# A change to a kernel

A Trainium2 kernel in raw Bass. Each change is traced through the code before it is run; then its result is given, and at the end why.

## The inputs

From the reference program:

~~~python
D_MODEL = 2048
BATCH = 1
SEQ = 256
DEPTH = 1
DEC_BATCH = 8
DEC_SEQ = 8
PAST_LEN = 256
PAGE_SIZE = 128
F32 = jnp.float32
N_META = 16
RMS_EPS = 1e-6
M_H = 4
M_DK = 128
M_DV = 256
M_CHUNK = 64
F_BIAS_INIT = 3.0
A_H = 8
A_DH = 128
IDX_H = 16
IDX_D = 64
TOPK_MAX = 256
Q_BLOCK = 128
REL_BUCKETS = 32
REL_MAX_DIST = 128
PEER_H = 8
PEER_DQ = 256
N_KEYS = 128
N_EXPERTS = N_KEYS * N_KEYS
PEER_TOPK = 16
PEER_BLOCK = 128
IN_SPLITS = (M_H * M_DK, M_H * M_DK, M_H * M_DV, M_H * M_DV, M_H, M_H,
             A_H * A_DH, A_H * A_DH, A_H * A_DH, IDX_H * IDX_D, IDX_D, IDX_H)
P_IN = sum(IN_SPLITS)
MIX = M_H * M_DV + A_H * A_DH
kernel_name = 'mlstm_dsa_peer_hybrid_step'
_drawn_inputs = setup_inputs
def setup_inputs(seed: int = 0) -> dict:
    key = jax.random.key(seed)
    ks = jax.random.split(key, 24)
    n_pages = PAST_LEN // PAGE_SIZE
    n_used = DEC_BATCH * n_pages
    n_pool = n_used + max(1, n_used // 4)
    def nrm(k, shape, s):
        return jax.random.normal(k, shape, F32) * s
    page_table = jax.random.permutation(ks[8], n_pool)[:n_used].reshape(DEC_BATCH, n_pages).astype(jnp.int32)
    return {
        'x_prompt': nrm(ks[0], (BATCH, SEQ, D_MODEL), 1.0),
        'x_sample': nrm(ks[1], (DEC_BATCH, DEC_SEQ, D_MODEL), 1.0),
        'cache_k': nrm(ks[2], (DEPTH, n_pool, PAGE_SIZE, A_H, A_DH), 1.0),
        'cache_v': nrm(ks[3], (DEPTH, n_pool, PAGE_SIZE, A_H, A_DH), 1.0),
        'cache_kidx': nrm(ks[4], (DEPTH, n_pool, PAGE_SIZE, IDX_D), 1.0),
        'state_C': nrm(ks[5], (DEPTH, DEC_BATCH, M_H, M_DK, M_DV), 0.1),
        'state_n': nrm(ks[6], (DEPTH, DEC_BATCH, M_H, M_DK), 0.1),
        'state_m': nrm(ks[7], (DEPTH, DEC_BATCH, M_H), 1.0),
        'page_table': page_table,
        'meta_tokens': nrm(ks[9], (N_META, D_MODEL), 1.0),
        'rel_bias': nrm(ks[10], (REL_BUCKETS, A_H), 0.5),
        'final_norm_g': 1.0 + nrm(ks[11], (D_MODEL,), 0.02),
        'norm1_g': 1.0 + nrm(ks[12], (DEPTH, D_MODEL), 0.02),
        'w_in': nrm(ks[13], (DEPTH, D_MODEL, P_IN), D_MODEL ** -0.5),
        'b_i': nrm(ks[14], (DEPTH, M_H), 0.1),
        'b_f': F_BIAS_INIT + nrm(ks[15], (DEPTH, M_H), 0.1),
        'mh_norm_g': 1.0 + nrm(ks[16], (DEPTH, M_H * M_DV), 0.02),
        'w_out': nrm(ks[17], (DEPTH, MIX, D_MODEL), MIX ** -0.5),
        'norm2_g': 1.0 + nrm(ks[18], (DEPTH, D_MODEL), 0.02),
        'peer_wq': nrm(ks[19], (DEPTH, D_MODEL, PEER_H * PEER_DQ), D_MODEL ** -0.5),
        'peer_k1': nrm(ks[20], (DEPTH, PEER_H, N_KEYS, PEER_DQ // 2), (PEER_DQ // 2) ** -0.5),
        'peer_k2': nrm(ks[21], (DEPTH, PEER_H, N_KEYS, PEER_DQ // 2), (PEER_DQ // 2) ** -0.5),
        'peer_u': nrm(ks[22], (DEPTH, N_EXPERTS, D_MODEL), D_MODEL ** -0.5),
        'peer_v': nrm(ks[23], (DEPTH, N_EXPERTS, D_MODEL), PEER_H ** -0.5),
    }
def setup_inputs(seed=0):
    import zlib
    import numpy as np
    out = dict(_drawn_inputs(seed))
    spreads = {}
    factors = {'final_norm_g': 8.423, 'b_f': 8.0, 'mh_norm_g': 3.107, 'norm2_g': 3.274}
    for name, (base, spread) in spreads.items():
        noise = np.random.default_rng([zlib.crc32(name.encode()), seed]).standard_normal(out[name].shape)
        drawn = base * np.exp(spread * noise) if base else spread * noise
        out[name] = __import__('jax').numpy.asarray(drawn.astype(out[name].dtype))
    for name, factor in factors.items():
        out[name] = (out[name] * factor).astype(out[name].dtype)
    return out
~~~

## The kernel

This version passes the check below. Parts that the changes do not touch are left out, as marked.

~~~python
from contextlib import ExitStack
import numpy as np
import concourse.bass as bass
from concourse import mybir
ALU = mybir.AluOpType
ACT = mybir.ActivationFunctionType
F32 = mybir.dt.float32
I32 = mybir.dt.int32
U32 = mybir.dt.uint32
FR = mybir.dt.float32r
AX_X = mybir.AxisListType.X
P = 128
D = 2048
KC = D // P
META, SEQ, SB, ST = 16, 256, 8, 8
TP = META + SEQ
TS = SB * ST
T = TP + TS
N = SEQ + TS
MH, DK, DV = 4, 128, 256
AH, DH = 8, 128
IH, ID = 16, 64
TOPK_P = 64
PAST, PAGE = 256, 128
TOPK_S = (PAST + ST) // 4
KS = PAST + ST
QW = AH * ST // 2
QG = AH // 2 * (QW + ST)
HS = TS // 2
NK = 128
PH, PK = 8, 16
BUCKETS = 32
EPS = 1e-6
NEG = -1.0e30
GONE = -3.0e38
C_MQ, C_MK, C_MV, C_MO = 0, 512, 1024, 2048
C_IG, C_FG = 3072, 3076
C_AQ, C_AK, C_AV, C_IQ, C_IK, C_IW = 3080, 4104, 5128, 6152, 7176, 7240
J_MQ, J_MK, J_MV, J_MO, J_AQ, J_AK, J_AV, J_IQ = 0, 4, 8, 16, 24, 32, 40, 48
NJ = 56
TILES = NJ + 2
SLOTS = [*range(J_IQ, J_IQ + 8)]
for pair in range(2):
    SLOTS += [J_MQ + 2 * pair, J_MQ + 2 * pair + 1, J_MK + 2 * pair, J_MK + 2 * pair + 1, *range(J_MV + 4 * pair, J_MV + 4 * pair + 4)]
SLOTS += [*range(J_MO, J_MO + 8), *range(J_AQ, J_IQ)]
HEAD_FIRST = 18
IX_FIRST = 34
NO_META = {*range(J_MQ, J_MQ + 4), *range(J_MO, J_MO + 8), *range(J_AQ, J_AQ + 8), *range(J_IQ, J_IQ + 8)}
NAT = [(0, 128), (128, 128), (256, 16), (TP, TS)]
XTILES = [(0, 128), (128, 128), (256, 80)]
# ... lines 51 to 56 stand in the diff
RING = KC - len(HELD)
SEEN = (META + P, TP)
SINCE = (0, 112, 240)
SCORE_AT = (0, 256, 400, 416)
SAMPLE_ORDER = (0, 4, 1, 5, 2, 6, 3, 7)
SAMPLE_BANK = {0: 0, 1: 0, 4: 1, 5: 1, 2: 2, 3: 2, 6: 3, 7: 3}
HD = 1024
HSTEPS = 6
POINTS_B = 2 * KC + 3 + 4 + 2 * KC + 1 + 8
LD = 256
SMALL_LOADS = 11
SM = 100
IROWS = MH + IH
def bucket_of(rel):
    rel = np.maximum(rel, 0)
    half = BUCKETS // 2
    nf = np.maximum(rel, 1).astype(np.float32)
    scale = np.float32(np.log(128 / half))
    large = half + (np.log(nf / np.float32(half)).astype(np.float32) / scale * np.float32(BUCKETS - half)).astype(np.int32)
    return np.where(rel < half, rel, np.minimum(large, BUCKETS - 1))
def head_row_at(h):
    return QW * (h // 2) + ST * (h % 2)
def constants():
    p = np.arange(P)
    out = {}
    out["ident"] = np.eye(P)
    out["ones"] = np.ones((P, P))
    out["iota"] = np.tile(np.arange(P), (P, 1))
    s = np.arange(TP)
    out["causal_p"] = np.stack([np.where(s[None] <= META + 128 * i + p[:, None], 0, NEG) for i in range(2)], 1).reshape(P, -1)
    t = META + np.arange(SEQ)
    out["decay_p"] = np.stack([np.where(c + p[:, None] <= t[None], 0, NEG) for c, _ in NAT[:3]], 1).reshape(P, -1)
    r = np.arange(TS)
    same = r[:, None] // ST == r[None] // ST
    out["decay_s"] = np.where(same & (r[:, None] <= r[None]), 0, NEG)
    ks = np.arange(KS)
    out["causal_s"] = np.where(ks[None] <= PAST + (r % ST)[:, None], 0, NEG)
    out["head_row"] = (np.arange(MH)[:, None, None] == np.arange(MH)[None, :, None]).repeat(P, 2).reshape(MH, -1)
    out["spread_h"] = np.arange(IROWS)[:, None] - MH == (p // ST)[None]
    out["same_t"] = (p % ST)[:, None] == np.tile(np.arange(ST), SB)[None]
    ht = np.arange(QW)
    out["pick_b"] = ((r // ST)[:, None, None] == np.arange(SB)[None, :, None]) & ((r % ST)[:, None, None] == (ht % ST)[None, None])
# ... lines 99 to 103 left out
    at, packed, col = {}, [], 0
    for name, a in out.items():
        at[name] = (col, a.shape)
# ... lines 107 to 109 left out
def plan_jobs():
# ... lines 111 to 113 left out
    early = [(key, n % 8) for n, key in enumerate(jobs)] + [(("gcols",), 4), (("bias", 0), 5), (("bias", 1), 6)] + [(("bt", h), 4 + h % 4) for h in range(AH)]
# ... lines 115 to 133 left out
    jobs = early + [(key, n % 8) for n, key in enumerate(jobs)]
# ... lines 135 to 150 left out
    order, home, turn, used = {}, {}, {}, [0] * 8
    for n, (key, b) in enumerate(jobs):
        order[key], home[key], turn[key] = n, b, used[b]
        used[b] += 1
    return order, home, turn
def build(nc, a, o, consts, const_at):
# ... lines 157 to 159 left out
    def at(name, offset, shape, dt=F32):
        return nc.alloc_sbuf_tensor_at(name, shape, dt, offset=base + offset, align_bytes=4)
    def sem(name):
        return ctx.enter_context(nc.semaphore(name))
    UV_DR = a["peer_uv"]
    ROUNDS = [PH * PK, PH * PK, PH * PK // 2]
    FIRST = [0, PH * PK, 2 * PH * PK]
    TOTAL = sum(ROUNDS)
    COLS = [P, P, TS]
    def tile_of(r):
        t = 0 if r < FIRST[1] else 1 if r < FIRST[2] else 2
        return t, r - FIRST[t]
    APART = tuple(range(3, PH * PK - 4, 4))
# ... lines 173 to 191 left out
    def tail_sync(sp, out):
# ... lines 193 to 213 left out
        def broadcast(dst, src, done):
            sp.dma_start(dst[:], bass.AP(tensor=src.tensor, offset=src.offset, ap=[[0, P], [1, D]])).then_inc(S[done], 16)
        sp.wait_ge(S["qpad_done"], SB)
        full_rows(a["w_out"][0], 0, range(1))
        sp.wait_ge(S["knew_done"], SB)
        full_rows(a["w_out"][0], 0, range(1, 3))
        take(sp, ("sL", SB - 1))
        full_rows(a["w_out"][0], 0, range(3, 6))
        xp, xs = a["x_prompt"][0], a["x_sample"].rearrange("b t d -> (b t) d")
        yp, ys = o["y_prompt"][0], o["y_sample"].rearrange("b t d -> (b t) d")
        take(sp, ("sP", SB - 1))
        full_rows(a["w_out"][0], 0, range(6, KC // 2))
        evacuated(sp, ("sT2",))
        sp.dma_start(h1[0][:], xp[0:P]).then_inc(S["xr_in"], 16)
        full_rows(a["w_out"][0], 0, range(KC // 2, KC))
        broadcast(g2, a["norm2_g"][0], "g2_in")
        full_rows(a["peer_wq"][0], 1, range(KC // 2))
        sp.dma_start(kT12[:], a["keys"].rearrange("d (n k) -> d n k", n=2 * PH)).then_inc(S["keys_in"], 16)
        full_rows(a["peer_wq"][0], 1, range(KC // 2, KC))
        take(sp, ("wq", 0, 3))
        sp.dma_start(h1[1][:], xp[P:2 * P]).then_inc(S["xr_in"], 16)
        for n in range(2):
            sp.dma_start(h1[2][TS * n:TS * n + TS, :], xs).then_inc(S["xr_in"], 16)
        weight_rows(a["w_out"][0], 2)
        weight_rows(a["peer_wq"][0], 3)
        broadcast(gf, a["final_norm_g"], "gf_in")
        for t in range(2):
            sp.wait_ge(S["y_done"], t + 1)
            out(yp[P * t:P * t + P], h1[t][:])
        for d in range(4):
            part = slice(512 * d, 512 * d + 512)
            sp.wait_ge(S["y_done"], 3 + d)
            out(ys[:, part], h1[2][0:TS, part])
    def tail_tensor(pe, open_bank, close, flip):
        def add_rows(r):
            t, j = tile_of(r)
            w = COLS[t]
            if r in APART:
                return
            if j == 0:
                if t == 0:
                    banks_idle(pe, ("pS", 0, 3), range(4, 8))
                elif t == 1:
                    banks_idle(pe, ("pS", 2, 3), range(4))
                elif t == 2:
                    pe.wait_ge(S["y_done"], 1)
            if t and j == 0:
# ... lines 261 to 267 stand in the diff
                for d in range(4):
                    pe.matmul(accs[t][d][0:w, :], ident[:, 0:w], h1[t][:, 512 * d:512 * d + 512], start=False, stop=False, skip_group_check=True)
            for d in range(4):
                mm = pe.matmul(accs[t][d][0:w, :], diag[(sums_by(r) - 1) % ND][:, 0:w], rows_in[r % NG][:, D + 512 * d:D + 512 * d + 512],
                               start=(r == 0), stop=last, skip_group_check=True)
            mm.then_inc(S["acc_done"], 1)
        def sample_turn():
            b = open_bank(("sT2",))
            evacuated(pe, ("sO",))
            for c in range(AH // 2):
                mm = flip(b[:, c * P:(c + 1) * P], outS[:, c * DH:(c + 1) * DH], P)
            close(mm)
        def query(t, q, what):
            b = open_bank((what, t, q))
            evacuated(pe, (("wq" if what == "qt" else "qt"), t, q))
            for n in range(4):
                part = slice((4 * q + n) * P, (4 * q + n + 1) * P)
                if what == "qt":
                    mm = flip(b[:, n * P:(n + 1) * P], qqn[t][:, part], P)
                else:
                    mm = pe.matmul(b[:, n * P:(n + 1) * P], x2T[t][:, 4 * q + n, :], kT12[:, 4 * q + n, :], start=True, stop=True)
            close(mm)
        def first_query(k):
            if k == KC - 4:
                query(0, 0, "qt")
            elif k == KC - 3:
                pe.wait_ge(S["keys_in"], 16)
                query(0, 0, "pS")
            elif k == KC - 2:
                query(0, 1, "qt")
        def product(part, lhs, beside):
            key = ("wo", "wq")[part % 2]
            if part < 2:
                outs = [open_bank((key, 0, d)) for d in range(4)]
                if part == 0:
                    pe.wait_ge(S["lhs_lo"], 1)
                def cell(k, d):
                    n = KC * part + k
                    pe.wait_ge(S["wk_lo"], n + 1)
                    cols = slice(512 * d, 512 * d + 512)
                    pe.matmul(outs[d][:], lh[:, k, :], wfh[n % NH][:, cols], start=(k == 0), stop=False)
                    pe.matmul(outs[d][:], ll[:, k, :], wfh[n % NH][:, cols], start=False, stop=False)
                    mm = pe.matmul(outs[d][:], lh[:, k, :], wfl[n % NF][:, cols], start=False, stop=(k == KC - 1))
# ... lines 311 to 389 left out
        while done[0] < TOTAL:
# ... lines 391 to 400 left out
    def tail_scalar(act, link):
        def exp_gate(t, h):
            act.wait_ge(S["best_done"], PH * t + h + 1)
# ... lines 404 to 414 left out
        def one_gelu(r):
            t, j = tile_of(r)
# ... lines 417 to 420 left out
            if t < 2:
                act.wait_ge(S["gate_done"], PH * t + j // PK + 1)
# ... lines 423 to 440 left out
        def project(g, beside):
            tiles = ((0,), (1, 2))[g]
            def squares_of(t, d):
                evacuated(act, ("wo", t, d))
                part = slice(512 * d, 512 * d + 512)
# ... lines 446 to 482 left out
            if g == 0:
                for n in range(KC + 2, 2 * KC):
                    weight_high(act, n)
                for q, what in ((0, "wq"), (1, "wq"), (0, "qt"), (0, "pS"), (1, "qt"), (2, "wq"), (3, "wq"),
                                (1, "pS"), (2, "qt"), (3, "qt"), (2, "pS"), (3, "pS")):
                    if what == "wq":
                        evacuate((what, 0, q), qqn[0][:, 512 * q:512 * q + 512])
                    else:
                        evacuate((what, 0, q), (x2T if what == "qt" else sc)[0][:, 4 * q:4 * q + 4, :])
                return
            else:
                for f in range(2):
                    for _ in range(KC):
                        beside()
                    if f == 0:
                        act.wait_ge(S["e_done"], PH)
                    for t in tiles:
                        for d in range(2 * f, 2 * f + 2):
                            evacuate(("wq", t, d), qqn[t][:, 512 * d:512 * d + 512])
            beside()
            for t in tiles:
                for q, what in ((0, "qt"), (1, "qt"), (0, "pS"), (2, "qt"), (1, "pS"), (3, "qt"), (2, "pS"), (3, "pS")):
                    evacuate((what, t, q), (x2T if what == "qt" else sc)[t][:, 4 * q:4 * q + 4, :])
                    if what == "pS":
                        beside()
        project(0, lambda: None)
        exp_gate(0, 0)
        point, done = [0], [0]
        gate_at = {HSTEPS * h - 1: (0, h) for h in range(1, PH)}
        for t in (1, 2):
            gate_at.update({POINTS_B + HSTEPS * (PH * (t - 1) + h) + 5: (t, h) for h in range(PH)})
        def beside():
            point[0] += 1
            while done[0] < min(rounds_by(point[0]), TOTAL):
                one_gelu(done[0])
                done[0] += 1
            if point[0] in gate_at:
                exp_gate(*gate_at[point[0]])
        project(1, beside)
        while done[0] < TOTAL:
            beside()
        nc.scalar.activation(nst[0][:, 6:7], ident[:, 0:1], ACT.Sqrt)
# ... lines 525 to 530 stand in the diff
                pool.wait_ge(S["c_rows"], 1)
            ids = expert2 if t == 2 else expert[t]
            for j in range(ROUNDS[t]):
                r = FIRST[t] + j
                if t < 2 and j % PK == 0:
                    pool.wait_ge(S["e_done"], PH * t + j // PK + 1)
# ... lines 537 to 543 stand in the diff
        def top_pair(tops, places, src):
            link(nc.vector.max(tops[:, 0:8], src))
            link(nc.vector.max_index(places[:, 0:8], tops[:, 0:8], src))
        def next_pair(tops, places, src):
            link(nc.vector.match_replace(src, tops[:, 0:8], src, GONE))
            link(nc.vector.max(tops[:, 8:16], src))
            link(nc.vector.max_index(places[:, 8:16], tops[:, 8:16], src))
        def key_of(n):
            link(nc.vector.tensor_tensor(equal[:], rows3(placef[:, n, :]), cols3(iota[:, 0:PK]), ALU.is_equal))
            link(nc.vector.tensor_tensor(equal[:], equal[:], cols3(bestf[:, n, :]), ALU.mult))
            link(nc.vector.tensor_reduce(slot[:, n, :], equal[:], AX_X, ALU.add))
        def head_step(t, h, u):
            if u < 2:
                if h % 2 == 0 and u == 0:
                    evacuated(dve, ("pS", t, h // 2))
                top_pair(best[:, u, :], besti[:, u, :], sc[t][:, 2 * h + u, :])
                next_pair(best[:, u, :], besti[:, u, :], sc[t][:, 2 * h + u, :])
            elif u == 2:
                link(nc.vector.tensor_tensor(cand[:].rearrange("p (k j) -> p k j", k=PK), rows3(best[:, 0, :]), cols3(best[:, 1, :]), ALU.add))
                link(nc.vector.tensor_copy(bestf[:], besti[:]))
                top_pair(sums, pair, cand[:])
            elif u == 3:
                next_pair(sums, pair, cand[:])
                nc.vector.tensor_tensor(gate[t][:, h, :], sums[:], sums[:, 0:1].to_broadcast([P, PK]), ALU.subtract).then_inc(S["best_done"], 1)
                link(nc.vector.tensor_scalar(place[:, 0, :], pair[:], 4, None, ALU.logical_shift_right))
                link(nc.vector.tensor_scalar(place[:, 1, :], pair[:], 15, None, ALU.bitwise_and))
                link(nc.vector.tensor_copy(placef[:], place[:]))
            elif u == 4:
# ... lines 572 to 578 stand in the diff
        def halves():
            dve.wait_ge(S["e_done"], PH * 3)
            dve.wait_ge(S["gate_done"], PH * 3)
            flat = gate[2][:].rearrange("p h k -> p (h k)")
# ... lines 583 to 589 stand in the diff
            dve.wait_ge(S["sums_sq"], t + 1)
            link(nc.vector.tensor_reduce(yst[0:w, 0:1], ssq[0:w, 0:4], AX_X, ALU.add))
            nc.vector.tensor_scalar(ssq[0:w, 0:1], yst[0:w, 0:1], 1.0 / D, EPS, ALU.mult, ALU.add).then_inc(S["sums_ms"], 1)
        def row_out(t):
            w = COLS[t]
            dve.wait_ge(S["sums_rms"], t + 1)
            link(nc.vector.reciprocal(yst[0:w, 1:2], ssq[0:w, 0:1]))
            dve.wait_ge(S["gf_in"], 16)
            for d in range(4):
                part = slice(512 * d, 512 * d + 512)
                ins = nc.vector.scalar_tensor_tensor(h1[t][0:w, part], accs[t][d][0:w, :], yst[0:w, 1:2], gf[0:w, part], ALU.mult, ALU.mult)
                if t == 2 or d == 3:
# ... lines 602 to 608 stand in the diff
            n = APART.index(r)
            dve.wait_ge(S["weight_done"], r + 1)
            if n:
                dve.wait_ge(S["apart_done"], n)
            nc.vector.scalar_tensor_tensor(h1[0][:], rows_in[r % NG][:, D:2 * D], dots[0][:, r:r + 1], h1[0][:], ALU.mult, ALU.add).then_inc(S["apart_done"], 1)
        def row_work(r):
            t, j = tile_of(r)
            if t and j == 1:
                row_mean(t - 1)
            if t and j == 2:
                row_out(t - 1)
        def project(g, beside):
            tiles = ((0,), (1, 2))[g]
            def add_input(t, d):
                part = slice(512 * d, 512 * d + 512)
                b = take(dve, ("wo", t, d))
                give(nc.vector.tensor_tensor(h1[t][:, part], h1[t][:, part], b[:], ALU.add), ("wo", t, d))
            if g == 0:
                for n in range(2, KC):
                    weight_low(dve, n)
                    if n == 5:
                        samples_twice()
            dve.wait_ge(S["xr_in"], 64 if g else 16)
            if g == 0:
                for d in range(2):
                    add_input(0, d)
                weight_low(dve, KC)
                for d in range(2, 4):
                    add_input(0, d)
            else:
                for f in range(2):
                    for _ in range(KC):
                        beside()
                    for t in tiles:
                        for d in range(2):
                            add_input(t, 2 * f + d)
            beside()
            dve.wait_ge(S["norm_sq"], g + 1)
            for t in tiles:
                link(nc.vector.tensor_reduce(nst[t][:, 5:6], nst[t][:, 0:4], AX_X, ALU.add))
                ins = nc.vector.tensor_scalar(nst[t][:, 4:5], nst[t][:, 5:6], 1.0 / D, EPS, ALU.mult, ALU.add)
            ins.then_inc(S["norm_ms"], 1)
# ... lines 651 to 653 left out
            for t in tiles:
                link(nc.vector.reciprocal(nst[t][:, 5:6], nst[t][:, 4:5]))
                for q in range(4):
                    part = slice(512 * q, 512 * q + 512)
                    nc.vector.scalar_tensor_tensor(x2n[t][:, part], h1[t][:, part], nst[t][:, 5:6], g2[:, part], ALU.mult, ALU.mult).then_inc(S["x2n_done"], 1)
# ... lines 659 to 670 left out
        def samples_twice():
            evacuated(dve, ("sT2",))
            link(nc.vector.tensor_tensor(ident2[:], ident[:, 0:TS], ident[:, TS:P], ALU.add))
# ... lines 674 to 681 left out
        left = [(0, h, u) for h in range(1, PH) for u in range(HSTEPS)]
        def beside():
            point[0] += 1
            last = min(rounds_by(point[0]), TOTAL)
# ... lines 686 to 699 left out
        for t in (1, 2):
            left += [(t, h, u) for h in range(PH) for u in range(HSTEPS)]
# ... lines 702 to 705 left out
        while done[0] < TOTAL:
# ... lines 707 to 709 left out
    with ctx:
# ... lines 711 to 715 left out
        small = 7232
# ... lines 717 to 719 left out
        xnat = at("xnat", PR, [P, 3, D])
# ... lines 721 to 727 left out
        g1 = at("g1", 8192, [P, D])
        squares = at("squares", 16384, [P, D])
# ... lines 730 to 767 left out
        bi = at("bi", small, [MH, 1])
        bf = at("bf", small + 4, [MH, 1])
        m0 = at("m0", small + 8, [MH, SB])
        pages = at("pages", small + 40, [1, SB * 2], I32)
        nrow = at("nrow", small + 104, [SB * MH, P])
        relb = at("relb", small + 616, [BUCKETS, AH])
        npr = at("npr", small + 648, [P, MH])
        nsa = at("nsa", small + 664, [P, SB * MH])
# ... lines 776 to 802 left out
        kT = [at(f"kT{s}", o_, [P, AH, KS]) for s, o_ in enumerate((NR, 113408, PR + 14528))]
        pz = at("pz", 96768, [P, 2, AH, 2 * HS - ST])
        vpage = [at(f"vpage{s}", o_, [P, 2, AH * DH]) for s, o_ in enumerate((PR + 6336, NR + 8448, PR + 22976, PR + 14528))]
# ... lines 806 to 810 left out
        scoreS = at("scoreS", 134752, [TS, KS])
        keepS = at("keepS", TS0 + 2304, [TS, KS])
        biasS = at("biasS", 133696, [P, KS])
        top8S = at("top8S", TS0 + 3360, [P, 8])
        logitS = [at(f"logitS{s}", AV + 2304 + s * 1056, [P, KS]) for s in range(2)]
        stS = at("stS", AV + 4416, [P, 4])
        outS = at("outS", 8192, [P, AH * DH // 2])
        h1 = [at(f"h1_{n}", 8192 + 8192 * n, [P, D]) for n in range(3)]
        rows_in = [at(f"rows_in{n}", 32768 + 16384 * n, [P, 2 * D]) for n in range(NG)]
        diag = [at(f"diag{n}", 98304 + 512 * n, [P, P]) for n in range(ND)]
        wk = [at(f"wk{n}", 100352 + 4096 * n, [P, HD]) for n in range(NW)]
        full_at = (88064, 62464, 70656, 100352, 108544, 116736, 78848)
        wf = [at(f"wf{n}", o_, [P, D]) for n, o_ in enumerate(full_at)]
        wfl = [at(f"wfl{n}", o_, [P, D], FR) for n, o_ in enumerate(full_at)]
        wfh = [at(f"wfh{n}", o_, [P, D], FR) for n, o_ in enumerate((29696, 54272, 46080, 37888))]
        held = [at(f"held{n}", o_, [P, D]) for n, o_ in enumerate((WR + 33024, 162560))]
        lh = at("lh", 16640, [P, KC, P], FR)
        ll = at("ll", 176384, [P, KC, P], FR)
        TK = 124928
        sums = at("sums", TK, [P, PK])
        pair = at("pair", TK + 64, [P, PK], U32)
        best = at("best", TK + 128, [P, 2, PK])
        besti = at("besti", TK + 256, [P, 2, PK], U32)
        bestf = at("bestf", TK + 384, [P, 2, PK])
        place = at("place", TK + 512, [P, 2, PK], U32)
        placef = at("placef", TK + 640, [P, 2, PK])
        slot = at("slot", TK + 768, [P, 2, PK])
        cand = at("cand", TK + 896, [P, PK * PK])
        equal = at("equal", TK + 1920, [P, PK, PK])
        gsum = [at(f"gsum{n}", TK + 2944 + 32 * n, [P, PH]) for n in range(3)]
        ssq = at("ssq", TK + 3040, [P, 4])
        yst = at("yst", TK + 3056, [P, 4])
        nst = [at(f"nst{n}", TK + 3072 + 32 * n, [P, 8]) for n in range(3)]
        ident2 = at("ident2", TK + 3168, [P, TS])
        gf = at("gf", WR + 33024, [P, D])
        mix2 = at("mix2", 128512, [P, KC, P])
        x2n = [at(f"x2n{n}", 154368 + 8192 * n, [P, D]) for n in range(3)]
        x2T = [at(f"x2T{n}", o_, [P, KC, P]) for n, o_ in enumerate((178944, WR + 33024 + 8192, 128512))]
        qqn = [at(f"qqn{n}", o_, [P, D]) for n, o_ in enumerate((187136, 178944, 187136))]
        sc = [at(f"sc{n}", o_, [P, 2 * PH, NK]) for n, o_ in enumerate((187136, 178944, 187136))]
        kT12 = at("kT12", 195328, [P, 2 * PH, NK])
        g2 = at("g2", 203520, [P, D])
# ... lines 853 to 858 stand in the diff
        accs = [bank[4:8], bank[0:4], bank[4:8]]
        rb_dram = nc.dram_tensor("rb_dram", (AH, RW), F32).ap()
        bank_free = [sem(f"bank_free{i}") for i in range(8)]
        mm_ready = sem("mm_ready")
        S = {n: sem(n) for n in (
            "const_in", "ki_sent", "v_sent", "m_sent", "small_in", "x_in0", "x_in1", "x_in2", "g1_in", "mean_done", "rms_done",
            "gate_rows", "bhot_in", "bt_in", "act_step", "vec_step", "square", "square_used",
            "rnorm_sqrt", "rnorm_done", "xn_done", "xnh_done", "xnl_done", "w_hi", "w_lo", "w_in0", "w_in1",
            "proj_mm", "proj_lo", "proj_hi", "gates", "gates_ln", "rows_done", "rows_exp",
            "decay_done", "decay_raw", "exp_step", "den", "var", "mk_copied", "mix_done", "ssq", "rms", "cout_sent", "c_in", "c_sent",
            "head_zero", "kwz_done", "natk_sent0", "natk_sent1", "out_sent", "row_sent", "relu_used", "logit_done",
            "exp_done", "prob_done", "iqz_zero", "iqz_done", "ki_in", "iqz_half", "sO_done", "pz_zero", "knew_done", "wz_done", "keepS_done",
            "qpad_zero", "qpad_done", "k_in0", "k_in1", "k_in2", "v_in0", "v_in1", "v_in2", "v_in_last", "logitS_done", "expS_done", "probS_done",
            "best_done", "gate_exp", "e_done", "wk_used", "wk_hi", "wk_lo", "lhs_hi", "lhs_lo", "xr_in", "g2_in", "keys_in", "norm_sq", "norm_ms", "norm_rms",
            "x2n_done", "mix_dup", "c_rows",
            "dot_done", "gelu_done", "gate_done", "weight_done", "diag_done", "acc_done", "apart_done", "sums_sq", "sums_ms", "sums_rms", "y_done", "gf_in",
        )}
        row_in = [sem(f"row_in{n}") for n in range(NG)]
        wk_in = [sem(f"wk_in{n}") for n in range(NW)]
        wf_in = [sem(f"wf_in{n}") for n in range(NF)]
        def take(eng, key):
            eng.wait_ge(mm_ready, JOB[key] + 1)
            return bank[HOME[key]]
        def give(ins, key):
            return ins.then_inc(bank_free[HOME[key]], 1)
        def evacuated(eng, key):
            eng.wait_ge(bank_free[HOME[key]], TURN[key] + 1)
        def banks_idle(eng, key, which=range(8)):
            for b in which:
                n = sum(1 for k in JOB if HOME[k] == b and JOB[k] <= JOB[key])
                if n > 0:
                    eng.wait_ge(bank_free[b], n)
        def tile_width(n):
            return SM if n == 1 else P
        def tile_tokens(n):
            return META if n >= 2 and SLOTS[n - 2] in NO_META else 0
        def evacuated_by(n):
            return ("proj_lo", 2 * (n // 4) + n % 4) if n % 4 < 2 else ("proj_hi", 2 * (n // 4) + n % 4 - 1)
        scale_k = float(DK) ** -0.5
        scale_a = float(DH) ** -0.5
        scale_i = float(ID) ** -0.5 * float(IH) ** -0.5
        block = ctx.enter_context(nc.Block())
        outs_sent = [0]
        @block.sync
        def _(sp):
# ... lines 904 to 921 left out
            sp.dma_start(g1[:], bass.AP(tensor=g.tensor, offset=g.offset, ap=[[0, P], [1, D]])).then_inc(S["g1_in"], 16)
# ... lines 923 to 946 left out
            src = bass.AP(tensor=rb_dram.tensor, offset=rb_dram.offset, ap=[[1, P], [RW, AH], [1, BTW]])
            sp.dma_start(bt_raw[:], src).then_inc(S["bt_in"], 16)
            for h in range(AH):
                src = bass.AP(tensor=rb_dram.tensor, offset=rb_dram.offset + RW * h + 8, ap=[[1, ST], [1, KS]])
# ... lines 951 to 994 left out
            for i, (_, w_) in enumerate(NAT):
                sp.dma_start(rows_out("kidx", i), nki[0:w_, i, :]).then_inc(S["ki_sent"], 16)
            for i, (_, w_) in enumerate(NAT):
# ... lines 998 to 1035 left out
        def _(pe):
# ... lines 1037 to 1065 left out
            def head_rows(h):
# ... lines 1067 to 1078 left out
                for f in range(2):
                    b = open_bank(("nV", h, f))
                    for j, (c, w) in enumerate(NAT):
                        mm = flip(b[0:w, j * P:(j + 1) * P], projT[:, J_MV + 2 * h + f, c:c + w], P)
                    close(mm)
            def head_sums(h):
                b = open_bank(("nK", h))
                for j, (c, w) in enumerate(NAT):
# ... lines 1087 to 1109 left out
            def head_states(h):
                pe.wait_ge(S["kwz_done"], h + 1)
                for n, q in enumerate(SAMPLE_ORDER):
                    g = SAMPLE_BANK[q]
                    rows_ = slice(TS // 2 * (q // 4), TS // 2 * (q // 4) + TS // 2)
# ... lines 1115 to 1138 left out
            for i, (_, w) in enumerate(XTILES):
# ... lines 1140 to 1148 left out
            for n in range(1, TILES):
# ... lines 1150 to 1153 left out
                if n == HEAD_FIRST - 2:
# ... lines 1155 to 1157 left out
                    for j, (c, w) in enumerate(NAT):
                        mm = flip(b[0:w, MH * j:MH * j + MH], crow[:, c:c + w], MH)
                    for j, (c, w) in enumerate(NTILES):
# ... lines 1161 to 1187 left out
            for i, (c, w) in enumerate(NAT):
                mm = flip(b[0:w, ID * i:ID * i + ID], ikT[0:ID, c:c + w], ID)
            close(mm)
            for i, (c, w) in enumerate(NAT):
# ... lines 1192 to 1241 left out
            def head_tokens(h, half):
                col = DH * (AH // 4 * half + h // 4)
# ... lines 1244 to 1263 left out
            for q in range(SB + 2):
# ... lines 1265 to 1268 left out
                if q >= 2:
# ... lines 1270 to 1275 left out
                    half, since = n // (SB // 2), HS - ST - ST * (n % (SB // 2))
                    for four in range(AH // 4):
                        for g in range(2):
                            for h in range(4 * four, 4 * four + 4):
                                mm = pe.matmul(head_tokens(h, half), pz[:, g, h, since:since + HS], values_at(n)[:, g, h * DH:(h + 1) * DH],
# ... lines 1281 to 1292 left out
            for half in range(2):
                for h in range(AH):
                    mm = pe.matmul(head_tokens(h, half), pzn[:, h, HS * half:HS * half + HS], av_nat[0:TS, 3, h * DH:(h + 1) * DH],
# ... lines 1296 to 1299 left out
        def _(act):
            steps = [0]
            def link(ins):
                steps[0] += 1
                ins.then_inc(S["act_step"], 1)
                act.wait_ge(S["act_step"], steps[0])
# ... lines 1306 to 1323 left out
            def tile_out(n):
                act.wait_ge(S["proj_mm"], n)
                t0 = tile_tokens(n)
                if n == 1:
                    for half in range(2):
                        nc.scalar.copy(ikT[ID * half:ID * half + ID, :], bank[1][0:ID, 0:T])
# ... lines 1330 to 1407 left out
            for i, (_, w) in enumerate(NAT):
                ins = nc.scalar.copy(nki[0:w, i, :], b[0:w, ID * i:ID * i + ID])
            give(ins, ("natki",))
            for i, (_, w) in enumerate(NAT):
# ... lines 1412 to 1460 left out
        def _(pool):
# ... lines 1462 to 1470 left out
            for h in range(MH):
# ... lines 1472 to 1475 left out
                nc.gpsimd.tensor_tensor(kwz[:], keys_, ends, ALU.mult).then_inc(S["kwz_done"], 1)
# ... lines 1477 to 1480 left out
            for n in range(2):
                rows_ = slice(ID * n, ID * n + ID)
# ... lines 1483 to 1506 left out
        def _(dve):
            steps = [0]
            def link(ins):
                steps[0] += 1
                ins.then_inc(S["vec_step"], 1)
                dve.wait_ge(S["vec_step"], steps[0])
            def row_scale(i):
# ... lines 1514 to 1516 left out
                nc.vector.tensor_scalar(r, r, 1.0 / D, EPS, ALU.mult, ALU.add).then_inc(S["mean_done"], 1)
# ... lines 1518 to 1520 left out
                nc.vector.scalar_tensor_tensor(xnat[0:w, i, :], xnat[0:w, i, :], s, g1[0:w, :], ALU.mult, ALU.mult).then_inc(S["xn_done"], 1)
# ... lines 1522 to 1528 left out
            def low(n):
                w = tile_width(n)
                dve.wait_ge(S["w_hi"], n)
                part = slice(P * (n % 2), P * (n % 2) + w)
# ... lines 1533 to 1538 left out
            def gate_inputs():
                b = bank[1]
                dve.wait_ge(S["proj_lo"], 1)
                nc.vector.tensor_scalar(li[:], b[ID:ID + MH, 0:T], bi[:, 0:1], None, ALU.add)
                nc.vector.tensor_scalar(mrow[:], b[96:96 + MH, 0:T], bf[:, 0:1], None, ALU.add).then_inc(S["gate_rows"], 1)
                dve.wait_ge(S["gate_rows"], 1)
                link(nc.vector.tensor_scalar(tmp[:], mrow[:], -1.0, None, ALU.mult))
                nc.vector.tensor_tensor(tmp[:], tmp[:], mrow[:], ALU.max).then_inc(S["gates"], 1)
            def scans(spans):
                for c, w, start in spans:
                    nc.vector.tensor_tensor_scan(bcum[:, c:c + w], lf[:, c:c + w], tmp[:, c:c + w], 0.0, ALU.add, ALU.add)
                    ins = nc.vector.tensor_tensor_scan(mrow[:, c:c + w], lf[:, c:c + w], li[:, c:c + w], start, ALU.add, ALU.max)
                link(ins)
            def gate_rows():
                link(nc.vector.tensor_tensor(rrow[:], bcum[:], mrow[:], ALU.subtract))
                nc.vector.tensor_tensor(crow[:], li[:], bcum[:], ALU.subtract)
                nc.vector.tensor_tensor(wrow[:, TP:T].rearrange("h (b t) -> h b t", t=ST), rrow[:, TP:T].rearrange("h (b t) -> h b t", t=ST),
                                        m0[:].rearrange("h (b a) -> h b a", a=1).to_broadcast([MH, SB, ST]), ALU.add).then_inc(S["rows_done"], 1)
            def index_sum(i, h):
# ... lines 1558 to 1560 left out
                if h == 0:
                    ins = nc.vector.tensor_scalar(keep[i][:, 0:w], relu[k % 3][:, 0:w], wcol[:, i, 0:1], None, ALU.mult)
                else:
                    ins = nc.vector.scalar_tensor_tensor(keep[i][:, 0:w], relu[k % 3][:, 0:w], wcol[:, i, h:h + 1], keep[i][:, 0:w], ALU.mult, ALU.add)
                ins.then_inc(S["relu_used"], 1)
                dve.wait_ge(S["relu_used"], k + 1)
            def best_eight(i, n):
                causal = const("causal_p")[:, i * TP:i * TP + SEEN[i]]
                scores = keep[i][:, 0:SEEN[i]]
                if n == 0:
                    link(nc.vector.tensor_tensor(scores, scores, causal, ALU.add))
                link(nc.vector.max(top8[:], scores))
                link(nc.vector.match_replace(scores, top8[:], scores, GONE))
                if n == TOPK_P // 8 - 1:
                    link(nc.vector.tensor_scalar(scores, scores, -2.0e38, NEG, ALU.is_gt, ALU.mult))
                    link(nc.vector.tensor_tensor(scores, scores, causal, ALU.add))
            mask = const("decay_p")
            def head_decay(h):
                b = take(dve, ("mR", h))
                for j in range(3):
                    w = NAT[j][1]
                    since = SINCE[j]
                    ins = nc.vector.scalar_tensor_tensor(gated[0:w, j, since:SEQ], b[0:w, since:SEQ], ccol[0:w, j, h:h + 1],
                                                         mask[0:w, j * SEQ + since:(j + 1) * SEQ], ALU.add, ALU.add)
                ins.then_inc(S["decay_raw"], 1)
                nc.vector.scalar_tensor_tensor(decayS[:], b[0:TS, SEQ:N], ccol[0:TS, 3, h:h + 1], const("decay_s"), ALU.add, ALU.add).then_inc(S["decay_raw"], 1)
                nc.vector.tensor_copy(abc[:], b[:, N:N + TS].rearrange("p (b t) -> p b t", t=ST)[:, :, ST - 1])
                give(nc.vector.tensor_tensor(qz[:, :, 0:ST], projT[:, J_MQ + h, TP:T].rearrange("p (b t) -> p b t", t=ST),
                                             b[:, N:N + TS].rearrange("p (b t) -> p b t", t=ST), ALU.mult), ("mR", h))
# ... lines 1590 to 1592 left out
                for j in range(3):
                    w = NAT[j][1]
                    part = gated[0:w, j, SINCE[j]:SEQ]
                    nc.vector.scalar_tensor_tensor(part, b[0:w, SCORE_AT[j]:SCORE_AT[j] + SEQ - SINCE[j]], scale_k, part, ALU.mult, ALU.mult)
                dve.wait_ge(S["decay_done"], 2 * h + 2)
                give(nc.vector.scalar_tensor_tensor(gatedS[:], b[0:TS, SCORE_AT[3]:SCORE_AT[3] + TS], scale_k, decayS[:], ALU.mult, ALU.mult), ("mS", h))
            def head_norm(h):
# ... lines 1600 to 1602 left out
                link(nc.vector.scalar_tensor_tensor(hst[:, 6:9], hst[:, 0:3], EPS, hst[:, 0:3], ALU.mult, ALU.mult))
                dve.wait_ge(S["ssq"], 3 * (h + 1))
                nc.vector.scalar_tensor_tensor(hst[:, 3:6], hst[:, 3:6], 1.0 / DV, hst[:, 6:9], ALU.mult, ALU.add).then_inc(S["var"], 1)
                dve.wait_ge(S["rms"], h + 1)
                link(nc.vector.reciprocal(hst[:, 9:12], hst[:, 3:6]))
                for i in range(2):
                    give(nc.vector.tensor_scalar(hnorm[i][:], b[i][:, 0:DV], hst[:, 9 + i:10 + i], None, ALU.mult), ("mN", h, i))
                give(nc.vector.tensor_scalar(hnormS[:], b[2][0:TS, 0:DV], hst[0:TS, 11:12], None, ALU.mult), ("sN", h))
            def head_states(h):
                for g, pair in enumerate(((0, 1), (4, 5), (2, 3), (6, 7))):
                    b = take(dve, ("sC", h, g))
                    for q in pair:
                        ins = nc.vector.scalar_tensor_tensor(C0[:, q, 0:DV], C0[:, q, 0:DV], abc[:, q:q + 1], b[:, DV * (q % 2):DV * (q % 2) + DV], ALU.mult, ALU.add)
                    give(ins, ("sC", h, g))
            def head_turns(h):
# ... lines 1618 to 1627 left out
                link(nc.vector.tensor_tensor(state_n, n0[:, :, h], abc[:], ALU.mult))
                give(nc.vector.tensor_tensor(state_n, state_n, b[:, 2 * TS:2 * TS + SB], ALU.add), ("sT", h))
# ... lines 1630 to 1635 left out
            for n in range(1, TILES + 2):
# ... lines 1637 to 1661 left out
                elif 48 <= n < 56:
# ... lines 1663 to 1665 left out
                    link(nc.vector.tensor_scalar(slot_, slot_, gcol[:, n:n + 1], None, ALU.mult))
                elif n == HEAD_FIRST - 1:
# ... lines 1668 to 1670 left out
                    for j, (_, w) in enumerate(NAT):
                        nc.vector.tensor_copy(ccol[0:w, j, :], b[0:w, MH * j:MH * j + MH])
                    for j, (_, w) in enumerate(NTILES):
# ... lines 1674 to 1693 left out
            for c, w in NTILES:
                nc.vector.tensor_tensor(mix[c // P][:, 0:AH, :], projT[:, J_MV:J_MV + AH, META + c:META + c + w],
                                        projT[:, J_MO:J_MO + AH, META + c:META + c + w], ALU.mult).then_inc(S["mix_done"], 1)
            for i, (_, w) in enumerate(NAT):
# ... lines 1698 to 1708 left out
            for i in range(2):
                if i:
                    dve.wait_ge(S["iqz_zero"], 1)
                    b = take(dve, ("wrep",))
                    give(nc.vector.tensor_tensor(n_block(wz), b[:, 0:TS].rearrange("p (b t) -> p b t", t=ST),
                                                 const("same_t").rearrange("p (b t) -> p b t", t=ST), ALU.mult), ("wrep",))
                    evacuated(dve, ("wrep",))
                    dve.sem_inc(S["wz_done"], 1)
                for h in range(AH + 1):
                    if h < AH:
# ... lines 1719 to 1723 left out
                        give(nc.vector.scalar_tensor_tensor(logit[k % 3][:, 0:w], b[:, 0:w], scale_a, bt[:, h, P - P * i:P - P * i + w], ALU.mult, ALU.add), ("aL", i, h))
                        evacuated(dve, ("aL", i, h))
                        nc.vector.tensor_tensor_reduce(logit[k % 3][:, 0:w], logit[k % 3][:, 0:w], keep[i][:, 0:w], -1.0, -GONE, ALU.add, ALU.min,
                                                       st[:, k % 2:k % 2 + 1]).then_inc(S["logit_done"], 1)
                    if h:
# ... lines 1729 to 1731 left out
                        nc.vector.tensor_scalar(logit[k % 3][:, 0:SEEN[i]], logit[k % 3][:, 0:SEEN[i]], st[:, 4 + k % 2:5 + k % 2], None, ALU.mult).then_inc(S["prob_done"], 1)
            b = take(dve, ("sScore",))
            give(nc.vector.tensor_tensor(scoreS[:], b[0:TS, 0:KS], const("causal_s"), ALU.add), ("sScore",))
# ... lines 1735 to 1742 left out
            link(nc.vector.tensor_scalar(keepS[:], scoreS[:], -2.0e38, NEG, ALU.is_gt, ALU.mult))
            nc.vector.tensor_tensor(keepS[:], keepS[:], const("causal_s"), ALU.add).then_inc(S["keepS_done"], 1)
            dve.wait_ge(S["iqz_done"], 1)
            link(nc.vector.tensor_reduce(same8[:], ident[0:TS, 0:TS].rearrange("p (b t) -> p b t", t=ST), AX_X, ALU.add))
            for q in range(SB + 1):
# ... lines 1748 to 1750 left out
                if q < SB:
# ... lines 1752 to 1754 left out
                    give(nc.vector.scalar_tensor_tensor(logitS[q % 2][:], b[:, 0:KS], scale_a, biasS[:], ALU.mult, ALU.add), ("sL", q))
                    evacuated(dve, ("sL", q))
                    nc.vector.tensor_reduce(stS[:, q % 2:q % 2 + 1], logitS[q % 2][:], AX_X, ALU.max, negate=True).then_inc(S["logitS_done"], 1)
                if q:
# ... lines 1759 to 1761 left out
                    nc.vector.tensor_scalar(newS[:, ST * n:ST * n + ST], logitS[n % 2][:, PAST:KS], top8S[:, n % 2:n % 2 + 1], None, ALU.mult)
                    nc.vector.tensor_scalar(logitS[n % 2][:, 0:PAST], logitS[n % 2][:, 0:PAST], top8S[:, n % 2:n % 2 + 1], None, ALU.mult).then_inc(S["probS_done"], 1)
            b = take(dve, ("sQ",))
            for h in range(AH):
                ins = nc.vector.tensor_tensor(pzn[:, h, :].rearrange("p (n t) -> p n t", t=ST),
                                              b[0:TS, head_row_at(h):head_row_at(h) + ST].rearrange("p (a t) -> p a t", a=1).to_broadcast([TS, SB, ST]),
                                              same8[:].rearrange("p (n a) -> p n a", a=1).to_broadcast([TS, SB, ST]), ALU.mult)
# ... lines 1769 to 1775 left out
OUTS = [("y_prompt", (1, SEQ, D)), ("y_sample", (SB, ST, D)),
# ... lines 1777 to 1780 left out
def kernel(**inputs):
# ... lines 1782 to 1794 left out
    small = np.zeros((D, SM), w.dtype)
    small[:, 0:ID] = w[:, C_IK:C_IK + ID]
    small[:, ID:ID + MH] = w[:, C_IG:C_IG + MH]
    small[:, ID + MH:ID + MH + IH] = w[:, C_IW:C_IW + IH]
    small[:, 96:96 + MH] = w[:, C_FG:C_FG + MH]
    arrays["in_w_small"] = small
    a["w_small"] = nc.dram_tensor("in_w_small", small.shape, F32, kind="ExternalInput").ap()
    arrays["in_peer_uv"] = np.concatenate([arrays.pop("in_peer_u")[0], arrays.pop("in_peer_v")[0]], 1)
    a["peer_uv"] = nc.dram_tensor("in_peer_uv", arrays["in_peer_uv"].shape, F32, kind="ExternalInput").ap()
# ... lines 1804 to 1809 left out
    arrays["in_keys"] = np.ascontiguousarray(keys.transpose(3, 0, 1, 2).reshape(P, 2 * PH * NK))
# ... lines 1811 to 1817 left out
~~~

## The check

Each version is built for the chip and then run in the instruction-level simulator with its race detector on. The run must end, and the outputs must be finite and agree with the reference within bounds. A version can fail by a data race, a semaphore race, a deadlock, NaN or inf, wrong values, a read of memory that it has not written, or a refusal by the build. The simulator fills memory that was never written with NaN and refuses most reads of bytes that still belong to an earlier tile.

## Change 1, to the kernel above

~~~diff
--- before.py
+++ after.py
@@ -51,6 +51,7 @@
 NTILES = [(0, 128), (128, 128), (256, 64)]
 BTW = 400
 RW = 528
+HALF = NK * NK // 2
 NG, ND, NW, NF, NH = 4, 4, 6, 7, 4
 NQ = 3
 HELD = (KC - 2, KC - 1)
@@ -261,7 +262,7 @@
                 for d in range(4):
                     pe.matmul(accs[t][d][0:w, :], ident[:, 0:w], h1[t][:, 512 * d:512 * d + 512], start=True, stop=False, skip_group_check=True)
             pe.wait_ge(S["diag_done"], sums_by(r))
-            pe.wait_ge(row_in[r % NG], 16 * (r // NG + 1))
+            pe.wait_ge(row_in[r % NG], 32 * (r // NG + 1))
             last = j == ROUNDS[t] - 1
             if t == 0 and last:
                 pe.wait_ge(S["apart_done"], len(APART))
@@ -525,6 +526,13 @@
         row_squares(2)
         row_root(2)
     def tail_pool(pool):
+        def upper_half(r):
+            t, j = tile_of(r)
+            pool.wait_ge(row_in[r % NG], 32 * (r // NG) + 16)
+            far = farther2 if t == 2 else farther[t]
+            nc.gpsimd.indirect_dma_start(out=rows_in[r % NG][:], out_offset=None, in_=UV_DR,
+                                         in_offset=bass.IndirectOffsetOnAxis(ap=far[:, j:j + 1], axis=0), element_offset=HALF * 2 * D,
+                                         bounds_check=HALF - 1, oob_is_err=False).then_inc(row_in[r % NG], 16)
         take(pool, ("wq", 0, 3))
         for t in range(3):
             if t == 2:
@@ -537,7 +545,11 @@
                 if r >= NG:
                     row_used(pool, r - NG)
                 nc.gpsimd.indirect_dma_start(out=rows_in[r % NG][:], out_offset=None, in_=UV_DR,
-                                             in_offset=bass.IndirectOffsetOnAxis(ap=ids[:, j:j + 1], axis=0)).then_inc(row_in[r % NG], 16)
+                                             in_offset=bass.IndirectOffsetOnAxis(ap=ids[:, j:j + 1], axis=0),
+                                             bounds_check=HALF - 1, oob_is_err=False).then_inc(row_in[r % NG], 16)
+                if r:
+                    upper_half(r - 1)
+        upper_half(TOTAL - 1)
     def tail_vector(dve, link):
         rows3 = lambda v: v.rearrange("p (k a) -> p k a", a=1).to_broadcast([P, PK, PK])
         cols3 = lambda v: v.rearrange("p (a k) -> p a k", a=1).to_broadcast([P, PK, PK])
@@ -572,7 +584,9 @@
                 key_of(0)
             else:
                 key_of(1)
-                nc.vector.scalar_tensor_tensor(expert[t][:, PK * h:PK * h + PK], slot[:, 0, :], float(NK), slot[:, 1, :], ALU.mult, ALU.add).then_inc(S["e_done"], 1)
+                ids = slice(PK * h, PK * h + PK)
+                link(nc.vector.scalar_tensor_tensor(expert[t][:, ids], slot[:, 0, :], float(NK), slot[:, 1, :], ALU.mult, ALU.add))
+                nc.vector.tensor_scalar(farther[t][:, ids].bitcast(U32), expert[t][:, ids].bitcast(U32), HALF, None, ALU.bitwise_xor).then_inc(S["e_done"], 1)
                 dve.wait_ge(S["gate_exp"], PH * t + h + 1)
                 link(nc.vector.reciprocal(gsum[t][:, h:h + 1], gsum[t][:, h:h + 1]))
                 nc.vector.tensor_scalar(gate[t][:, h, :], gate[t][:, h, :], gsum[t][:, h:h + 1], None, ALU.mult).then_inc(S["gate_done"], 1)
@@ -583,7 +597,8 @@
             for n in range(2):
                 half = slice(TS * n, TS * n + TS)
                 link(nc.vector.tensor_copy(gate2[half, :], flat[half, half]))
-                ins = nc.vector.tensor_copy(expert2[half, :], expert[2][half, half])
+                nc.vector.tensor_copy(expert2[half, :], expert[2][half, half])
+                ins = nc.vector.tensor_copy(farther2[half, :], farther[2][half, half])
             ins.then_inc(S["c_rows"], 1)
         def row_mean(t):
             w = COLS[t]
@@ -602,7 +617,7 @@
                     ins.then_inc(S["y_done"], 1)
         def one_dot(r):
             t, j = tile_of(r)
-            dve.wait_ge(row_in[r % NG], 16 * (r // NG + 1))
+            dve.wait_ge(row_in[r % NG], 32 * (r // NG + 1))
             u = rows_in[r % NG][:, 0:D]
             nc.vector.tensor_tensor_reduce(u, u, x2n[t][:], 1.0, 0.0, ALU.mult, ALU.add, dots[t % 2][:, j:j + 1]).then_inc(S["dot_done"], 1)
         def apart(r):
@@ -853,6 +868,8 @@
         expert = [at(f"expert{n}", 2048 + 512 * n, [P, PH * PK], I32) for n in range(3)]
         gate = [at(f"gate{n}", 3584 + 512 * n, [P, PH, PK]) for n in range(3)]
         dots = [at(f"dots{n}", 5120 + 512 * n, [P, PH * PK]) for n in range(2)]
+        farther = [at(f"farther{n}", o_, [P, PH * PK], I32) for n, o_ in enumerate((6144, 6656, 1536))]
+        farther2 = at("farther2", small + 512, [P, PH * PK // 2], I32)
         expert2 = at("expert2", small, [P, PH * PK // 2], I32)
         gate2 = at("gate2", small + 256, [P, PH * PK // 2])
         bank = [ctx.enter_context(nc.psum_tensor(f"bank{i}", [P, 512], F32)) for i in range(8)]
~~~

### Trace

1. The diff, in order.
 - `HALF = NK * NK // 2` = 8192, a new constant.
 - `add_rows` (PE): its `row_in[r % NG]` wait goes from 16 to 32 per use of the slot.
 - `tail_pool`: new `upper_half(r)`, which waits on `row_in`, then runs a second gather into the same `rows_in[r % NG]` from `farther`/`farther2`, with `element_offset=HALF * 2 * D` and a bound of 8191.
 - The main gather gets the same bound. `upper_half(r - 1)` follows it, with one more call after the loop.
 - `head_step`, last unit: the expert write becomes a `link`, and a new XOR writes `farther[t]` and carries `e_done`.
 - `halves`: copies `farther[2]` into `farther2`, which carries `c_rows`.
 - `one_dot` (DVE): wait of 32 per use.
 - New SBUF: `farther` at 6144, 6656 and 1536 (512 B each), `farther2` at `small + 512` (256 B).

2. Index arithmetic. The expert id is 128*slot0 + slot1, from 0 to 16383. Id 5: the lower gather takes row 5; 5 XOR 8192 = 8197 exceeds 8191, so the upper gather skips it. Id 8191: lower takes it, 16383 is skipped above. Id 8192: lower skips it; the XOR gives 0, and offset 8192 rows of 4096 elements reaches row 8192. Id 16383: XOR 8191, row 16383. Each id is served by exactly one gather, and `peer_uv` rows are 2*D wide, so the element offset equals 8192 rows.

3. Is the XOR legal and exact? Input and output are both viewed as U32, with one integer immediate. The Trainium skill says that in raw-bit mode AND/OR/XOR are exact on the 32-bit lane and an immediate is a raw pattern. The immediate form stands elsewhere as `tensor_scalar(place[:, 1, :], pair[:], 15, None, ALU.bitwise_and)`. The instruction has one tensor input, so it cannot be the one with two SBUF inputs in different quadrants from which the two-quadrant hazard starts.

4. Vector order in `head_step`. XOR reads `expert[t][:, ids]` straight after its writer, a same-engine read-after-write that needs a wait. `link(...)` supplies it: increment `vec_step`, then wait. `e_done` now rides on the later instruction, so `e_done` = n covers both index tables for n heads. It still counts one per head, 24 in all, which matches `PH * 3`.

5. `halves`. It waits `e_done` 24, so `farther[2]` is complete. For n = 0 partitions 0-63 take columns 0-63; for n = 1 partitions 64-127 take columns 64-127. All 128 partitions by 64 columns of `farther2` are written. The last copy increments `c_rows`; the earlier `expert2` copies lie in front of it on the Vector queue, which the Trainium skill calls strict FIFO. One step away, `match_replace`-style reuse is not involved, since these are disjoint destinations.

6. Semaphore values on slot 0. Round 0: lower brings `row_in[0]` to 16, Pool waits 32*0+16 = 16, upper brings it to 32. Consumers wait 32. Round 4: lower to 48, Pool waits 48, upper to 64, consumers wait 64. Round 316: 316//4 = 79, Pool waits 2544, consumers wait 2560. Can another increment satisfy the wait for 16? The upper DMA is issued only after that wait, and the next lower only after `row_used(pool, r - NG)`, whose consumers wait for the full 32. So two DMAs never share the semaphore in flight, which is the warning on that skill page. The body of `row_used` is left out.

7. Writes to one slot. Lower and upper both target `rows_in[r % NG]`. The full-count wait in `upper_half` orders them. Rows skipped by lower still hold old bytes, but no consumer reads until 32, when upper has filled them. `apart(r)` waits `weight_done` r+1, which follows the dot of the same round and thus 32. No printed wait on `row_in` keeps the factor 16.

8. Progress inside a tile. Trip r issues lower(r), then upper(r-1). Lower(r) needs round r-4 consumed, whose upper went out in trip r-3. Trip 0 has no upper; the final call serves round 319. That part closes.

9. Does the one-trip lag add a dependency at head boundaries? Trip 16 first runs `pool.wait_ge(S["e_done"], ...)` for 2, so upper(15) now waits for head 1. Dot 15 on Vector must therefore not precede step (0, 1, 5), at point 6. At trip 128 the wait is 9, so upper(127) waits for tile 1's first head, whose last step falls near point `POINTS_B` + 6 = 86. At trip 256, upper(255) waits for `c_rows`, after all heads of tile 2, near point 176. If Vector issues dot 127 before point 86, or dot 255 before `halves`, Pool and Vector wait on each other for ever. The pacing is `rounds_by(point)`, left out together with the inner lines of `beside`. The printed lines bound it only from above by the gates: round 128 itself must come after head 0 of tile 1. The margin of one round stays undecided; it is the open place in this change.

10. Space. `dots` ends at 5120+1024 = 6144; `farther` 0 and 1 fill 6144-7168, below `small` = 7232. `farther` 2 fills 1536-2048, just below `expert` at 2048. If the first constants sit at 0 in dictionary order, `ident`, `ones` and `iota` take 0-1536, so `iota`, still read by `key_of`, would stay clear; the base of the constants is left out. `causal_p` and the decay masks are last read in the earlier phases by Vector itself.

11. `farther2` at `small + 512` to `small + 768`. `gate2` ends at `small + 512`, so no tail tensor collides. Earlier names there are the end of `nrow`, `relb` (616-648), `npr` (648-664) and `nsa` (664-792). If `npr` or `nsa` feed an output DMA, Vector must be ordered after its completion before `halves`. Those DMAs and their waits are left out. `halves` runs very late, behind 24 heads, but lateness alone is not an order.

12. Weighing. Index split, counts, DMA order, the new link and operand legality all close on printed lines. Places that rest on unseen lines include a possible Pool-Vector cycle at trips 128 and 256 (deadlock), and the reuse of `nsa` bytes (data race). Neither follows from what is printed. The riskiest new access is the second gather into a filled slot, closed by `pool.wait_ge(row_in[r % NG], 32 * (r // NG) + 16)`. The forecast is a pass, with deadlock the main risk.

Verdict before the run: it passes the check (chance of passing: 59 in 100).

### Result

The version passed the check. It also gave the right result on a Trainium2 chip.

## Why change 1 passed

A near version failed with a data race:

~~~text
RaceCondition: Single-core race (core 0)
WRITE(rows_in0_163) without proper synchronization with prior op WRITE(rows_in0_163) that updates row_in0 to 16, but this WRITE only waited on row_in0 >= 0. Both are SDMA packets (numbered per (queue, engine) ring, over the whole run, in the order their producers registered them): prior is packets on SWDGE queue 0 (qPoolDynamic) engines 0,1,2,3,4,5,6,7,8,9,10,11,12,13,14,15 (#0 on engine 0); current is packets on SWDGE queue 0 (qPoolDynamic) engines 0,1,2,3,4,5,6,7,8,9,10,11,12,13,14,15 (#1 on engine 0): same ring (engine 0), but no packet from #0 up to (not including) #1 carries DMB or WB, an [cut]
[cut]
~~~

From that version to this one:

~~~diff
--- before.py
+++ after.py
@@ -527,4 +527,11 @@
         row_root(2)
     def tail_pool(pool):
+        def upper_half(r):
+            t, j = tile_of(r)
+            pool.wait_ge(row_in[r % NG], 32 * (r // NG) + 16)
+            far = farther2 if t == 2 else farther[t]
+            nc.gpsimd.indirect_dma_start(out=rows_in[r % NG][:], out_offset=None, in_=UV_DR,
+                                         in_offset=bass.IndirectOffsetOnAxis(ap=far[:, j:j + 1], axis=0), element_offset=HALF * 2 * D,
+                                         bounds_check=HALF - 1, oob_is_err=False).then_inc(row_in[r % NG], 16)
         take(pool, ("wq", 0, 3))
         for t in range(3):
@@ -541,8 +548,7 @@
                                              in_offset=bass.IndirectOffsetOnAxis(ap=ids[:, j:j + 1], axis=0),
                                              bounds_check=HALF - 1, oob_is_err=False).then_inc(row_in[r % NG], 16)
-                far = farther2 if t == 2 else farther[t]
-                nc.gpsimd.indirect_dma_start(out=rows_in[r % NG][:], out_offset=None, in_=UV_DR,
-                                             in_offset=bass.IndirectOffsetOnAxis(ap=far[:, j:j + 1], axis=0), element_offset=HALF * 2 * D,
-                                             bounds_check=HALF - 1, oob_is_err=False).then_inc(row_in[r % NG], 16)
+                if r:
+                    upper_half(r - 1)
+        upper_half(TOTAL - 1)
     def tail_vector(dve, link):
         rows3 = lambda v: v.rearrange("p (k a) -> p k a", a=1).to_broadcast([P, PK, PK])
~~~

The easiest place to break is the pair of gathers that share `rows_in[r % NG]` as `out`. `pool.wait_ge(row_in[r % NG], 32 * (r // NG) + 16)` makes Pool hold the second until the first's full 16 has arrived: 16 in round 0, 2544 in round 316. The next lower gather into the slot follows `row_used(pool, r - NG)`, whose body is left out.

The near version issued both gathers back to back in one trip with no `row_in` wait between. Its message reports just that: two writes of `rows_in0_163`, both on SWDGE queue 0, the second having "only waited on row_in0 >= 0". The rule comes from the message and from the Trainium skill on DMA, which says two DMAs on the same engine and queue are not ordered and the issuer must wait on the completion semaphore.

By the printed arithmetic every id is in bounds for exactly one gather, so the rows really written should be disjoint. The printed part of the message names only the tile, not rows of it, so the checker likely counts the full destination. Whether the near version would harm a chip was not run.

Issuing `upper_half(r - 1)` after lower(r) likely lets the wait overlap the next gather. Consumers wait for `32 * (r // NG + 1)`, so they see both.

The trace in hindsight. The forecast was right. Steps 6 and 7 decided it: the wait for 16 orders the two writes, and 32, 2544 and 2560 recount correctly. Step 9 left a Pool-Vector cycle open at trips 128 and 256, resting on the unseen `rounds_by` and inner `beside` lines; its 9 agrees with `PH * t + j // PK + 1`, and its 86 and 176 agree with `POINTS_B` = 80. The run ended, so the passing version has no such deadlock in the simulator. Steps 10 and 11 left the constants' base and the reuse of `nsa` bytes open, again on left-out lines; the checker reported no race there. Step 2 shows the two gathers' rows are disjoint, but the trace did not ask whether the checker would still count them as one destination.

To carry over. When one gather into a tile is split into two bounded gathers on one semaphore, with no drain between them, check that the second waits on the first's full completion count, even on the same queue and even if the indices make the written rows disjoint, and that every consumer's count is raised to cover both.
